# A change to a kernel

A Trainium2 kernel in raw Bass. Each change is traced through the code before it is run; then its result is given, and at the end why.

## The inputs

From the reference program:

~~~python
D_MODEL = 1024
BATCH = 1
SEQ = 256
DEPTH = 2
CHUNK = 64
HG_HEADS = 4
HG_DK = 128
HG_W = HG_HEADS * HG_DK
RET_HEADS = 4
RET_DK = 128
RET_DV = 256
RET_QK = RET_HEADS * RET_DK
RET_V = RET_HEADS * RET_DV
ML_HEADS = 4
ML_DK = 128
ML_DV = 256
ML_QK = ML_HEADS * ML_DK
ML_V = ML_HEADS * ML_DV
CONV_W = 4
D_FF = 4 * D_MODEL
EPS = 1e-6
GATE_CAP = 15.0
ROPE_BASE = 10000.0
N_EVEN = (DEPTH + 1) // 2
N_ODD = DEPTH // 2
EVEN_IN = 4 * HG_W + 2 * RET_QK + 2 * RET_V
EVEN_OUT = HG_W + RET_V
ODD_IN = 2 * ML_QK + 2 * ML_V + 2 * ML_HEADS
DEPTH_2 = 1
N_HEADS_ATTN = 8
HEAD_DIM = 64
ATTN_WIDTH = N_HEADS_ATTN * HEAD_DIM
MOBA_BLOCK = 256
MOBA_TOPK = 3
Q_CHUNK = 32
ROPE_THETA = 500000.0
ROT_DIM = HEAD_DIM // 4
CONV_WIDTH = 512
CONV_K = 3
N_BRANCH = 2
IN_COLS = 3 * ATTN_WIDTH + 3 * CONV_WIDTH + N_BRANCH * D_MODEL
N_GROUPS = 4
EXPERTS_PER_GROUP = 8
N_EXPERTS = N_GROUPS * EXPERTS_PER_GROUP
TOPK_IN_GROUP = 2
D_EXPERT = 512
MOE_BLOCK = 128
N_MOD = 6
def setup_inputs(seed=0):
    out = dict(first_inputs(seed))
    for name, value in second_inputs(seed + 1).items():
        if name != "x":
            out[name + "_2"] = value
    return out
def setup_inputs(seed=0):
    import zlib
    import numpy as np
    out = dict(_drawn_inputs(seed))
    spreads = {}
    factors = {'hg_lower_bound': 2.865,
     'od_conv_b': 6.742,
     'b_ada_2': 5.265,
     'g_norm1_2': 8.0,
     'g_norm2_2': 35.877,
     'g_q_2': 64.0,
     'g_k_2': 64.0,
     'conv_b_2': 64.0,
     'b_rg_2': 64.0,
     'b_re_2': 64.0,
     'w_pa_2': 3.709}
    for name, (base, spread) in spreads.items():
        noise = np.random.default_rng([zlib.crc32(name.encode()), seed]).standard_normal(out[name].shape)
        drawn = base * np.exp(spread * noise) if base else spread * noise
        out[name] = __import__('jax').numpy.asarray(drawn.astype(out[name].dtype))
    for name, factor in factors.items():
        out[name] = (out[name] * factor).astype(out[name].dtype)
    return out
~~~

## The kernel

This version passes the check below. Parts that the changes do not touch are left out, as marked.

~~~python
from contextlib import ExitStack
import numpy as np
import concourse.bass as bass
from concourse import mybir
F32 = mybir.dt.float32
ALU = mybir.AluOpType
ACT = mybir.ActivationFunctionType
AX = mybir.AxisListType
P = 128
T = 256
TT = T // P
D = 1024
# ... lines 13 to 15 left out
NB = 512
# ... lines 17 to 19 left out
QK = 128
AH, AD = 8, 64
NE, NG, EG, DE = 32, 4, 8, 512
# ... lines 23 to 27 left out
EV_IN, EV_OUT = 10, 3
MLP_B = 2 * (FF // NB)
OD_IN, OD_OUT = 6, 2
IN2, PA, PB, WO = 10, 1, 1, 2
B_EV_IN = 0
B_EV_OUT = B_EV_IN + EV_IN
B_MLP0 = B_EV_OUT + EV_OUT
B_OD_IN = B_MLP0 + MLP_B
B_OD_OUT = B_OD_IN + OD_IN
# ... lines 37 to 53 left out
C_STEP = C_PLACE + 64
C_KEEP = C_STEP + 8
M_LEV = 0
M_DEC = M_LEV + 8 * P
M_CS = M_DEC + 4 * 3 * P
M_END = M_CS + 4 * 64
R_G = 0
R_CW = 32
R_CB = 64
R_G1, R_G2 = 72, 80
R_CW2 = 88
R_CB2 = 100
R_C = 104
R_END = 112
PROJ_BLOCKS = ([B_EV_IN + b for b in range(EV_IN)] + [B_OD_IN + b for b in range(OD_IN)]
# ... lines 69 to 75 stand in the diff
MIX_OD = [(4, 0, 2048, 0), (6, 1, 2048, 0), (5, 0, 2560, 4), (7, 1, 2560, 4)]
Y_BLOCKS = [B_EV_OUT + EV_OUT - 1, B_OD_OUT + OD_OUT - 1]
NGRP = FF // NB
RELUS = 2 + 3 * (NGRP - 1)
ADA_PARTS = 2
AR_END = 14592
CAP = 32
GRP = 4
QUADS = NE // GRP
QB = 3 * GRP
MOE_BLOCKS = QUADS * QB
MOE_SLOTS = (10, 6, 7, 3, 1, 9, 5, 4, 2, 0, 8)
NSLOT = len(MOE_SLOTS)
def moe_block_slot(j):
    return MOE_SLOTS[j % NSLOT]
# ... lines 91 to 99 left out
def layer_phase(b):
    return (b >= B_MLP0) + (b >= B_OD_IN) + (b >= B_MLP1) + (b >= B_IN2)
def relus(l, g):
    return RELUS * l + 2 + 3 * g
def shape_constants():
# ... lines 105 to 127 left out
    mix[:, M_LEV:M_LEV + P] = s == t
    for n in range(7):
        m = 1 << n
        mix[:, M_LEV + (n + 1) * P:M_LEV + (n + 2) * P] = (
# ... lines 132 to 134 left out
        at = M_DEC + h * 3 * P
# ... lines 136 to 145 left out
def block_program(nc, A, out):
    ctx = ExitStack()
    with ctx:
        sems = {}
        def sem(name):
            if name not in sems:
                sems[name] = ctx.enter_context(nc.semaphore(name))
            return sems[name]
# ... lines 154 to 163 left out
        AR = sb("arena", P, AR_END)
# ... lines 165 to 177 left out
        PS = ctx.enter_context(nc.psum_tensor("PS", [P, 8, NB], F32))
        GB = PR[:, 0, 0:D]
        def ar(at, *shape):
            n = int(np.prod(shape))
            v = AR[:, at:at + n]
            if len(shape) == 1:
                return v
            names = "abcd"[:len(shape)]
            return v.rearrange(f"p ({' '.join(names)}) -> p {' '.join(names)}",
                               **{c: k for c, k in zip(names[:-1], shape[:-1])})
        K1 = 1024
        QT, KTT, BT = ar(0, 4, T), ar(K1, 4, T), ar(2 * K1, 4, T)
        EX = [ar((3 + i) * K1, K1) for i in range(2)]
        QS = [ar((5 + i) * K1, 4, T) for i in range(2)]
# ... lines 192 to 197 stand in the diff
        LB = ar(3 * K1, 3, 512)
        BO = ar(10 * K1, 512)
        LF = ar(5 * K1, 2, 512)
        RR = XN[:, :, :]
        RT = ar(0, 8, T)
        PT = ar(2 * K1, 4, 3 * P)
        HB = ar(4 * K1, 2 * K1)
        YT = ar(8 * K1, 12, T)
        CR = ar(11 * K1, 8 * (T + 3))
        CRv = CR.rearrange("p (a b) -> p a b", a=8)
        CT = ar(0, 8, T)
        HBW = ar(6 * K1, 4, 3 * P)
        GR = AR[0:4, 4 * K1:6 * K1].rearrange("p (a b) -> p a b", a=8)
        T2 = ar(0, 8, T)
# ... lines 212 to 225 left out
        AC = PRF[:, 2 * K1:5 * K1].rearrange("p (a b) -> p a b", a=ADA)
# ... lines 227 to 230 left out
        def product_sums(b):
            m = SEVEN.index(b)
# ... lines 233 to 241 left out
        def part_rows(b):
# ... lines 243 to 249 left out
            if b >= B_OD_IN:
# ... lines 251 to 275 left out
        def midb(ap, n):
            return ap.unsqueeze(1).to_broadcast([P, n, ap.shape[1]])
        def moe_slot(j):
# ... lines 279 to 287 left out
            if s == WSLOTS + 5:
                return AR[:, 2 * K1:2 * K1 + BW]
            at = AR_END - (WSLOTS + 4 - s) * BW
            return AR[:, at:at + BW]
# ... lines 292 to 318 left out
        def row_loads(queue, loads):
            for at, col, src in loads:
                queue.dma_start(ROWS[at:at + src.shape[0], col:col + P], src).then_inc(sem("rows_in"), 16)
# ... lines 322 to 336 left out
        def _(sp):
            def load(b, src):
# ... lines 339 to 341 left out
                sp.dma_start(W[:, s, :].rearrange("p (k n) -> p k n", n=src.shape[2]), src)\
# ... lines 343 to 347 left out
            def ld(name, dst, src):
                sp.dma_start(dst, src).then_inc(sem(name), 16)
# ... lines 350 to 352 left out
            def expert_load(j, at=slice(0, BW)):
                q, kind, x = j // QB, j % QB // GRP, j % GRP
                e = q * GRP + x
                src = (w1f[e * D:(e + 1) * D], w3f[e * D:(e + 1) * D], w2f[e * DE:(e + 1) * DE])[kind]
                sp.dma_start(moe_slot(j)[:, at], src.rearrange("(p k) n -> p (k n)", p=P)[:, at])\
                  .then_inc(sem(f"slot{moe_block_slot(j)}_full"), 16)
            for b in range(EV_IN):
# ... lines 360 to 362 left out
                elif b == 2:
                    row_loads(nc.sync, ROW_LOADS[1:])
                    ld("mix_in", MX, A["mix"])
                    ld("mix_in", CK[:, P:C_KEEP], A["keep"][:, P:C_KEEP])
# ... lines 367 to 370 left out
            def ada_load(l, i):
# ... lines 372 to 375 left out
                src = n_type(A["w_ada_2"][0], n // ADA_PARTS * NB)[:, k, :]
                sp.dma_start(AWH[i % len(AWH)], src).then_inc(sem(f"ada{i % len(AWH)}_full"), 16)
# ... lines 378 to 391 left out
            for b in range(OD_IN):
                load(B_OD_IN + b, n_type(A["od_w_in"][0], b * NB))
# ... lines 394 to 407 left out
            def last_load(x, half):
                e, at = NE - GRP + x, slice(half * NB, (half + 1) * NB)
                src = w2f[e * DE:(e + 1) * DE].rearrange("(p k) n -> p k n", p=P)
                dst = moe_slot(MOE_BLOCKS - GRP + x).rearrange("p (k n) -> p k n", k=4)
                sp.dma_start(dst[:, :, at], src[:, :, at]).then_inc(sem(f"last{half}_full"), 16)
# ... lines 413 to 435 left out
            sp.wait_ge(sem("part_sum"), len(SEVEN))
# ... lines 437 to 460 left out
        def _(pool):
# ... lines 462 to 475 left out
                                        ALU.add, ALU.add).then_inc(sem("mean_ready"), 1)
                pool.wait_ge(sem("mean_ready"), powers[0])
                nc.gpsimd.tensor_tensor(ST[:, at:at + 1], ST[:, at:at + 1], ST[:, 192:193], ALU.pow)\
                    .then_inc(sem("rstd_ready"), 1)
            def norm_powers(n):
                mean_power(0, None, "x_sq", 3 * n + 1)
                mean_power(1, 4, "x_sq", 3 * n + 3)
            def y_powers(r):
                mean_power(2, None, "y_sq", 3 * r + 1)
                mean_power(3, 5, "y_sq", 3 * r + 3)
            def gains(r, name, count):
                pool.wait_ge(sem(name), count)
                nc.gpsimd.dma_start(GB, A["norm_g"][r // 2, 1 + 2 * (r % 2)].partition_broadcast(P))\
                    .then_inc(sem("gain_in"), 16)
# ... lines 490 to 503 stand in the diff
            t1 = PR[:, 1, 0:512].rearrange("p (h d) -> p h d", h=8)
            t2 = PR[:, 1, 512:1024].rearrange("p (h d) -> p h d", h=8)
            steps = [0]
            def rope_step(out_, in0, in1, op):
                nc.gpsimd.tensor_tensor(out_, in0, in1, op).then_inc(sem("rope_step"), 1)
                steps[0] += 1
                pool.wait_ge(sem("rope_step"), steps[0])
            for tt in range(TT):
                cos = midb(MX[:, M_CS + tt * 64:M_CS + tt * 64 + 64], 8)
                sin = midb(MX[:, M_CS + 128 + tt * 64:M_CS + 128 + tt * 64 + 64], 8)
                x1, x2 = x[:, tt, :, 0, :], x[:, tt, :, 1, :]
                rope_step(t1, x1, cos, ALU.mult)
                rope_step(t2, x2, sin, ALU.mult)
                rope_step(r[:, tt, :, 0, :], t1, t2, ALU.subtract)
# ... lines 518 to 541 left out
        def _(pe):
# ... lines 543 to 564 left out
            def proj_block(b, norm=None):
                s, n = slot_of(b), proj_n[0]
                pe.wait_ge(sem(f"slot{s}_full"), fulls(b))
                if n >= 2:
                    pe.wait_ge(sem("proj_taken"), n - 1)
                for tt in range(TT):
                    if norm == 4:
                        pe.wait_ge(sem("hT_ready"), 16 + tt + 1)
                        pe.wait_ge(sem("hT_high"), tt + 1)
                    elif norm is not None:
                        pe.wait_ge(sem("hT_ready"), 4 * norm + 2 * tt + 2)
                    for k in range(KT):
                        last = mm(PS[:, 2 * (n % 2) + tt, :], HT[:, k, tt * P:(tt + 1) * P], wn(s)[:, k, :],
                                  start=(k == 0), stop=(k == KT - 1))
                last.then_inc(sem("block_used"), 1)
                proj_n[0] += 1
            def seven_block(b):
                s, n, m = slot_of(b), proj_n[0], SEVEN.index(b)
                w = wn(s)
                b11, t1, b21, b22 = w[:, 0:4, 0:T], w[:, 0:4, T:NB], w[:, 4:8, 0:T], w[:, 4:8, T:NB]
                t2, t3, t4 = product_sums(b)
                s1, s2, s3, s4 = row_sums(b)
                bank = 2 * (n % 2)
                x, z, y = PS[:, bank, 0:T], PS[:, bank + 1, 0:T], PS[:, bank + 1, T:NB]
                def product(at, lhs, rhs, first):
                    for k in range(4):
                        last = mm(at, lhs[:, k, :], rhs[:, k, :], start=(first and k == 0), stop=(k == 3),
                                  skip_group_check=not first)
                    return last
                pe.wait_ge(sem(f"slot{s}_full"), fulls(b))
                pe.wait_ge(sem("row_sums"), 1 + layer_phase(b))
                pe.wait_ge(sem("col_sums"), 2 * m + 1)
                pe.wait_ge(sem("proj_taken"), n - 1)
                product(x, HT[:, 0:4, 0:P], b11, True).then_inc(sem("proj_part"), 1)
                product(y, s1, t1, True).then_inc(sem("proj_part"), 1)
                pe.wait_ge(sem("part_read"), 4 * m + 1)
                product(x, s2, t2, False).then_inc(sem("proj_part"), 1)
                pe.wait_ge(sem("part_read"), 4 * m + 2)
                product(y, s4, b22, False)
                pe.wait_ge(sem("part_read"), 4 * m + 3)
                product(x, s3, t3, False).then_inc(sem("proj_part"), 1)
                product(z, HT[:, 4:8, 0:P], b21, True).then_inc(sem("proj_part"), 1)
                pe.wait_ge(sem("part_read"), 4 * m + 4)
                pe.wait_ge(sem("col_sums"), 2 * m + 2)
                product(x, HT[:, 4:8, P:T], t4, False).then_inc(sem("block_used"), 1)
                proj_n[0] += 1
# ... lines 611 to 656 left out
            proj_block(B_EV_IN, 0)
            seven_block(B_EV_IN + 1)
# ... lines 659 to 662 left out
            seven_block(B_EV_IN + 2)
# ... lines 664 to 669 left out
            nc.tensor.transpose(PS[:, 4, 0:R_END], ROWS[0:R_END, 0:P], IDN[0:R_END, 0:R_END])
            nc.tensor.transpose(PS[:, 5, 0:48], ROWS[0:48, P:2 * P], IDN[0:48, 0:48])\
                .then_inc(sem("cols_ready"), 1)
            seven_block(B_EV_IN + 3)
            pe.wait_ge(sem("mix_in"), 32)
            pe.wait_ge(sem("hg_lf"), 1)
            pe.wait_ge(sem("hg_kT"), 2)
            for tt in range(TT):
                for h in range(4):
                    last = mm(PS[:, 6 + tt, h * P:(h + 1) * P], LF[:, tt, h * P:(h + 1) * P],
                              CK[:, C_TRI:C_TRI + P], start=True, stop=True)
            last.then_inc(sem("hg_b_raw"), 1)
            def level(n):
                if n == 0:
                    pe.wait_ge(sem("hg_qT"), 2)
# ... lines 685 to 691 stand in the diff
                bank = 4 + 2 * (n % 2)
                if n == 8:
                    for h in range(4):
                        last = mm(PS[:, bank, h * P:(h + 1) * P], k[:, h, 0:P], q[:, h, P:T],
                                  start=True, stop=True)
                else:
                    for tt in range(TT):
                        for h in range(4):
                            last = mm(PS[:, bank + tt, h * P:(h + 1) * P], k[:, h, tt * P:(tt + 1) * P],
                                      q[:, h, tt * P:(tt + 1) * P], start=True, stop=True)
                last.then_inc(sem("hg_prod"), 1)
# ... lines 703 to 709 stand in the diff
                    level(n)
            seven_block(B_EV_IN + 8)
            pe.wait_ge(sem("hg_masked"), 8)
            pe.wait_ge(sem("hg_s01"), 1)
            for tt in range(TT):
                for h in range(4):
                    o = PS[:, 6 + tt, h * P:(h + 1) * P]
                    last = mm(o, SC[:, 4 * tt + h, :], PR[:, tt, 2 * NB + h * P:2 * NB + (h + 1) * P],
                              start=True, stop=(tt == 0))
                    if tt:
                        last = mm(o, S01[:, h, :], PR[:, 0, 2 * NB + h * P:2 * NB + (h + 1) * P],
                                  start=False, stop=True)
            last.then_inc(sem("mix_out"), 1)
            pe.wait_ge(sem("rope_done"), 1)
# ... lines 724 to 729 left out
            seven_block(B_EV_IN + 9)
# ... lines 731 to 741 left out
            def values(col, n, dens=None, tile0=None):
                pe.wait_ge(sem("score_p"), 4 * n)
                for tt in range(TT):
                    for h in range(4):
                        v = slice(col + h * RV_D, col + (h + 1) * RV_D)
                        o = PS[:, 4 + 2 * tt + h // 2, (h % 2) * RV_D:(h % 2 + 1) * RV_D]
                        parts = [(PT[:, h, 0:P], 0)] if tt == 0 else [(PT[:, h, P:2 * P], 0), (PT[:, h, 2 * P:3 * P], 1)]
                        for i, (left, st) in enumerate(parts):
                            last = mm(o, left, PR[:, st, v], start=(i == 0), stop=(i == len(parts) - 1))
                        if dens is not None:
                            for i, (left, st) in enumerate(parts):
                                last = mm(dens[:, tt, h:h + 1], left, ONE[:, 0:1],
                                          start=(i == 0), stop=(i == len(parts) - 1))
# ... lines 755 to 760 left out
            out_block(B_EV_OUT, YT, 0, True, False, tile1=[("proj_taken", EV_IN)])
# ... lines 762 to 765 left out
            def seven_up(l, g):
                b = MLP_BASES[l] + g
                s, m = slot_of(b), SEVEN.index(b)
# ... lines 769 to 785 left out
                pe.wait_ge(sem("col_sums"), 2 * m + 1)
# ... lines 787 to 795 left out
                pe.wait_ge(sem("col_sums"), 2 * m + 2)
# ... lines 797 to 843 left out
            proj_block(B_OD_IN, 2)
            seven_block(B_OD_IN + 1)
# ... lines 846 to 851 left out
            seven_block(B_OD_IN + 2)
            pe.wait_ge(sem("gates_taken"), 1)
            pe.wait_ge(sem("proj_taken"), EV_IN + 2)
# ... lines 855 to 858 left out
            seven_block(B_OD_IN + 3)
# ... lines 860 to 870 left out
            proj_block(B_OD_IN + 4)
            pe.wait_ge(sem("conv_done"), 1)
            scores(CT, (("wexp_in", 1),) * 4)
            pe.wait_ge(sem("proj_taken"), EV_IN + 5)
            values(1024, 2, dens=PS[:, 0:2, 0:4], tile0="mix_out")
            seven_block(B_OD_IN + 5)
            mixed_T(MIX_OD[:2], "od_y_half", (1, 2))
            pe.wait_ge(sem("mix_T"), 7)
            out_block(B_OD_OUT, YT, 0, True, False, tile1=[("mix_T", 8), ("proj_taken", EV_IN + OD_IN)])
# ... lines 880 to 886 left out
            E0 = EV_IN + OD_IN
            proj_block(B_IN2_AT[0], 4)
            for b in range(1, 4):
                seven_block(B_IN2_AT[b])
# ... lines 891 to 895 left out
            seven_block(B_IN2_AT[4])
# ... lines 897 to 907 left out
            seven_block(B_IN2_AT[5])
# ... lines 909 to 915 left out
            seven_block(B_IN2_AT[6])
# ... lines 917 to 928 left out
            seven_block(B_IN2_AT[7])
# ... lines 930 to 938 left out
            seven_block(B_IN2_AT[8])
            pe.wait_ge(sem("pa_taken"), 1)
            out_block(B_PB, YBT, 0, True, True, bank=4, mark=False)
            seven_block(B_IN2_AT[9])
# ... lines 943 to 1075 left out
        def _(act):
            a = nc.scalar.activation
            chain = [0]
            def link(ins):
                chain[0] += 1
                ins.then_inc(sem("act_step"), 1)
                act.wait_ge(sem("act_step"), chain[0])
            n_proj = [0]
            def evac(cols, func, scale=1.0):
                n = n_proj[0]
                act.wait_ge(sem("block_used"), PROJ_BLOCKS[n] + 1)
                src = PS[:, 2 * (n % 2):2 * (n % 2) + 2, :]
                a(PR[:, :, cols:cols + NB], src, func, scale=scale).then_inc(sem("proj_taken"), 1)
                n_proj[0] += 1
                act.wait_ge(sem("proj_taken"), n + 1)
# ... lines 1091 to 1094 left out
            def part(b, i):
                m, bank = SEVEN.index(b), part_bank(b)
                at = (0, 512, T, 768)[i]
                src = PS[:, bank + 1, T:NB] if i == 1 else PS[:, bank, 0:T]
                act.wait_ge(sem("proj_part"), 5 * m + i + 1)
                a(part_rows(b)[:, at:at + T], src, ACT.Copy).then_inc(sem("part_read"), 1)
            def parts(b):
                for i in range(4):
                    part(b, i)
            def finish(b, cols, func=ACT.Copy, scale=1.0):
                m, n = SEVEN.index(b), PROJ_BLOCKS.index(b)
                act.wait_ge(sem("part_sum"), m + 1)
                act.wait_ge(sem("block_used"), b + 1)
                last = a(PR[:, 1, cols:cols + T], PS[:, 2 * (n % 2), 0:T], func, scale=scale)
                if func != ACT.Copy or scale != 1.0:
                    top, low = PR[:, 0, cols:cols + NB], PR[:, 1, cols + T:cols + NB]
                    a(top, top, func, scale=scale)
                    last = a(low, low, func, scale=scale)
                last.then_inc(sem("proj_taken"), 1)
                n_proj[0] += 1
                act.wait_ge(sem("proj_taken"), n + 1)
# ... lines 1116 to 1133 left out
            evac(0, ACT.Silu)
            parts(B_EV_IN + 1)
            finish(B_EV_IN + 1, NB, ACT.Sigmoid)
            part(B_EV_IN + 2, 0)
            part(B_EV_IN + 2, 1)
            act.wait_ge(sem("hg_qT_raw"), 1)
            for tt in range(TT):
                a(QT[:, :, tt * P:(tt + 1) * P], PS[:, 4 + tt, :].rearrange("p (h t) -> p h t", h=4), ACT.Copy)\
                    .then_inc(sem("hg_qT"), 1)
            part(B_EV_IN + 2, 2)
            act.wait_ge(sem("hg_f"), 1)
            a(LF, PR[:, :, NB:2 * NB], ACT.Ln).then_inc(sem("hg_lf"), 1)
            part(B_EV_IN + 2, 3)
            part(B_EV_IN + 3, 0)
            part(B_EV_IN + 3, 1)
            finish(B_EV_IN + 2, 2 * NB)
            part(B_EV_IN + 3, 2)
            act.wait_ge(sem("cols_ready"), 2)
            link(a(GC[:, 8:R_END], PS[:, 4, 8:R_END], ACT.Copy))
            a(BC[:, :], PS[:, 5, 0:48], ACT.Copy).then_inc(sem("cols_taken"), 1)
            part(B_EV_IN + 3, 3)
            act.wait_ge(sem("hg_b_raw"), 1)
            for tt in range(TT):
                a(BT[:, :, tt * P:(tt + 1) * P], PS[:, 6 + tt, :].rearrange("p (h t) -> p h t", h=4), ACT.Copy)\
                    .then_inc(sem("hg_bT"), 1)
            finish(B_EV_IN + 3, 3 * NB, ACT.Silu)
            a(CS, GC[:, R_C:R_C + 8], ACT.Silu).then_inc(sem("c_silu"), 1)
            kinds = {4: (ACT.Copy, 1.0), 5: (ACT.Copy, QK ** -0.5), 6: (ACT.Copy, 1.0), 7: (ACT.Copy, 1.0)}
# ... lines 1162 to 1176 stand in the diff
                a(dst, src, ACT.Square).then_inc(sem(name), 1)
            squares(PS[:, 6:8, :], HB[:, 0:1024].rearrange("p (a b) -> p a b", a=2), "mix_out", 1, "mix_sq")
            for q in range(4):
                tt, half = q // 2, q % 2
                act.wait_ge(sem("ret_T_raw"), q + 1)
                a(RT[:, 4 * half:4 * half + 4, tt * P:(tt + 1) * P],
                  PS[:, 4 + half, :].rearrange("p (h t) -> p h t", h=4), ACT.Copy).then_inc(sem("ret_T"), 1)
            parts(B_EV_IN + 9)
            finish(B_EV_IN + 9, 9 * NB, ACT.Silu)
            def shifted_norm(n):
                for tt in range(TT):
                    act.wait_ge(sem("xT_ready"), 4 * n + 2 * tt + 2)
                    for k in range(4, KT):
                        last = a(HT[:, k, tt * P:(tt + 1) * P], PS[:, 5 + 2 * tt, (k - 4) * P:(k - 3) * P],
                                 ACT.Identity, bias=MC[:, 2 * (n - 4), k:k + 1], scale=GM[:, n - 4, k:k + 1])
# ... lines 1192 to 1202 left out
            def mlp(l, base):
# ... lines 1204 to 1207 left out
                def relu(dst, src):
                    a(dst, src, ACT.Relu).then_inc(sem("hid_relu"), 1)
# ... lines 1210 to 1216 left out
                for g in range(1, NGRP):
                    b = base + g
                    parts(b)
                    act.wait_ge(sem("block_used"), b + 1)
                    relu(HID[:, 4 * g:4 * g + 2, P:T], PS[:, part_bank(b), 0:T].rearrange("p (f t) -> p f t", f=2))
                    act.wait_ge(sem("part_sum"), SEVEN.index(b) + 1)
# ... lines 1223 to 1256 left out
            evac(0, ACT.Copy)
            parts(B_OD_IN + 1)
            finish(B_OD_IN + 1, NB)
# ... lines 1260 to 1268 left out
            parts(B_OD_IN + 2)
# ... lines 1270 to 1274 left out
            part(B_OD_IN + 3, 0)
            part(B_OD_IN + 3, 1)
            finish(B_OD_IN + 2, 2 * NB)
            act.wait_ge(sem("gate_dve"), 2)
            a(GR[:, 6, :], GR[:, 5, :], ACT.Exp, scale=-1.0).then_inc(sem("gates_done"), 1)
            part(B_OD_IN + 3, 2)
            part(B_OD_IN + 3, 3)
            finish(B_OD_IN + 3, 3 * NB)
# ... lines 1283 to 1286 left out
            evac(4 * NB, ACT.Sigmoid)
# ... lines 1288 to 1295 left out
            part(B_OD_IN + 5, 0)
            head_squares(1)
            for i in range(1, 4):
                part(B_OD_IN + 5, i)
            finish(B_OD_IN + 5, 5 * NB, ACT.Sigmoid)
# ... lines 1301 to 1306 left out
            evac(0, ACT.Copy)
            parts(IN[1])
            part(IN[2], 0)
            part(IN[2], 1)
            finish(IN[1], NB)
            for tt in range(TT):
                a(HB[:, tt * D:(tt + 1) * D], PR[:, tt, 0:D], ACT.Square).then_inc(sem("mix_sq"), 1)
            part(IN[2], 2)
            part(IN[2], 3)
            parts(IN[3])
            finish(IN[2], 2 * NB)
# ... lines 1318 to 1322 left out
            finish(IN[3], 3 * NB)
            parts(IN[4])
# ... lines 1325 to 1329 left out
            part(IN[5], 0)
            part(IN[5], 1)
            finish(IN[4], 4 * NB)
# ... lines 1333 to 1335 left out
            part(IN[5], 2)
# ... lines 1337 to 1340 left out
            part(IN[5], 3)
            for h in range(5, AH):
                logit_exps(h)
            finish(IN[5], 5 * NB)
# ... lines 1345 to 1348 left out
            parts(IN[6])
# ... lines 1350 to 1353 left out
            part(IN[7], 0)
            part(IN[7], 1)
            finish(IN[6], 6 * NB, ACT.Sigmoid)
            part(IN[7], 2)
            part(IN[7], 3)
# ... lines 1359 to 1366 left out
            finish(IN[7], 7 * NB, ACT.Sigmoid)
            for b in range(8, 10):
                parts(IN[b])
                finish(IN[b], b * NB, ACT.Sigmoid)
# ... lines 1371 to 1412 left out
        def _(dve):
            v = nc.vector
            chain = [0]
            def link(ins):
                chain[0] += 1
                ins.then_inc(sem("dve_step"), 1)
                dve.wait_ge(sem("dve_step"), chain[0])
            def tell(ins, name, value):
                ins.then_inc(sem(name), 1)
                dve.wait_ge(sem(name), value)
# ... lines 1423 to 1427 left out
            def norm(gain, shift=None):
# ... lines 1429 to 1435 left out
                for q in range(4):
                    tt, half = q // 2, q % 2
                    dst = HT[:, 4 * half:4 * half + 4, tt * P:(tt + 1) * P]
                    src = PS[:, 4 + q, :].rearrange("p (k t) -> p k t", k=4)
                    if shift is None:
                        dve.wait_ge(sem("xT_ready"), 4 * n + q + 1)
                        v.tensor_tensor(dst, src, colb(gain[:, 4 * half:4 * half + 4], P), ALU.mult)\
                            .then_inc(sem("hT_ready"), 1)
                    elif half == 0:
                        dve.wait_ge(sem("xT_ready"), 4 * n + q + 1)
                        for j in range(4):
                            k = 4 * half + j
                            last = v.tensor_scalar(dst[:, j, :], src[:, j, :], gain[:, k:k + 1], shift[:, k:k + 1],
# ... lines 1449 to 1451 left out
            def residual(r):
# ... lines 1453 to 1457 left out
                def added(tt, at, count):
                    tell(v.scalar_tensor_tensor(X[:, tt, at], XN[:, tt, at], ST[:, 2 + tt:3 + tt], X[:, tt, at],
# ... lines 1460 to 1483 left out
            def col_sums(b):
                m, s = SEVEN.index(b), slot_of(b)
                w = wn(s)
                b11, b12, b22 = w[:, 0:4, 0:T], w[:, 0:4, T:NB], w[:, 4:8, T:NB]
                t2, t3, _ = product_sums(b)
                dve.wait_ge(sem(f"slot{s}_full"), fulls(b))
                if m:
                    dve.wait_ge(sem("proj_part"), 5 * m - 4)
                link(v.tensor_tensor(t3, b22, b12, ALU.subtract))
                if m:
                    dve.wait_ge(sem("proj_part"), 5 * m - 2)
                link(v.tensor_tensor(t2, t3, b11, ALU.add))
                tell(v.tensor_tensor(b12, b12, b11, ALU.subtract), "col_sums", 2 * m + 1)
            def last_sum(b):
                m = SEVEN.index(b)
                t2, _, t4 = product_sums(b)
                if m:
                    dve.wait_ge(sem("proj_part"), 5 * m - 1)
                v.tensor_tensor(t4, wn(slot_of(b))[:, 4:8, 0:T], t2, ALU.subtract).then_inc(sem("col_sums"), 1)
            def part_sums(b, cols):
                m, n = SEVEN.index(b), PROJ_BLOCKS.index(b)
                c = part_rows(b)
                dve.wait_ge(sem("part_read"), 4 * m + 4)
                dve.wait_ge(sem("proj_part"), 5 * m + 5)
                link(v.tensor_tensor(PR[:, 0, cols:cols + NB], c[:, 0:NB], PS[:, 2 * (n % 2) + 1, :], ALU.add))
                tell(v.tensor_tensor(PR[:, 1, cols + T:cols + NB], c[:, NB:NB + T], c[:, NB + T:2 * NB], ALU.add),
                     "part_sum", m + 1)
# ... lines 1511 to 1518 left out
            def head_norm(src, sq, groups, width, g, gate, tmp, name, value, gate_at=None):
                v.tensor_reduce(ST[:, 16:16 + groups], sq, AX.X, ALU.add).then_inc(sem("sums_ready"), 1)
                rstd()
                link(v.tensor_tensor(tmp, src, colb(ST[:, 16:16 + groups], width), ALU.mult))
                link(v.tensor_tensor(tmp, tmp, midb(g, groups), ALU.mult))
# ... lines 1524 to 1526 left out
                for tt in range(TT):
                    tell(v.tensor_tensor(gate[tt], gate[tt], tmp[:, tt * half:(tt + 1) * half, :], ALU.mult),
# ... lines 1529 to 1535 left out
            tell(v.tensor_tensor(LB, LB, midb(BO, 3), ALU.subtract), "lb_shifted", 1)
            col_sums(B_EV_IN + 1)
            last_sum(B_EV_IN + 1)
# ... lines 1539 to 1542 left out
            link(v.tensor_tensor(BO, BO, LB[:, 0, :], ALU.mult))
            link(v.tensor_scalar(LB[:, 1, :], BO, -1.0, 1.0, ALU.mult, ALU.add))
            col_sums(B_EV_IN + 2)
            last_sum(B_EV_IN + 2)
            part_sums(B_EV_IN + 1, NB)
            dve.wait_ge(sem("proj_taken"), 2)
            F = PR[:, :, NB:2 * NB]
            link(v.tensor_tensor(F, F, midb(LB[:, 1, :], 2), ALU.mult))
            tell(v.tensor_tensor(F, F, midb(BO, 2), ALU.add), "hg_f", 1)
            col_sums(B_EV_IN + 3)
            last_sum(B_EV_IN + 3)
            part_sums(B_EV_IN + 2, 2 * NB)
            dve.wait_ge(sem("hg_fT_raw"), 1)
            for tt in range(TT):
                tell(v.tensor_scalar(KTT[:, :, tt * P:(tt + 1) * P],
# ... lines 1558 to 1570 stand in the diff
                    ev = ex.rearrange("p (n x m) -> p n x m", x=2, m=m)
                    groups = 1024 // (2 * m)
                    ref = bv[:, :, 0, m - 1:m].to_broadcast([P, groups, m])
                    if n == 7:
                        link(v.tensor_copy(ev[:, :, 1, :], bv[:, :, 1, :]))
                    else:
                        link(v.tensor_tensor(ev[:, :, 1, :], bv[:, :, 1, :], ref, ALU.subtract))
                    tell(v.tensor_tensor(ev[:, :, 0, :], ref, bv[:, :, 0, :], ALU.subtract), "hg_diff", n)
                else:
                    bv = BT.rearrange("p h (c m) -> p h c m", c=4)
                    ev = ex.rearrange("p (h c m) -> p h c m", h=4, c=4)
                    def end(c):
                        return bv[:, :, c, CH - 1:CH].to_broadcast([P, 4, CH])
                    link(v.tensor_copy(ev[:, :, 2, :], bv[:, :, 2, :]))
                    link(v.tensor_tensor(ev[:, :, 3, :], bv[:, :, 3, :], end(2), ALU.add))
                    link(v.tensor_tensor(ev[:, :, 1, :], end(1), bv[:, :, 1, :], ALU.subtract))
                    link(v.tensor_tensor(ev[:, :, 0, :], end(0), bv[:, :, 0, :], ALU.subtract))
                    tell(v.tensor_tensor(ev[:, :, 0, :], ev[:, :, 0, :], end(1), ALU.add), "hg_diff", n)
            def masked(n):
# ... lines 1590 to 1618 stand in the diff
            dve.wait_ge(sem("mix_sq"), 1)
            dve.wait_ge(sem("head_in"), 80)
            gate = [PR[:, tt, 1536:2048].rearrange("p (h d) -> p h d", h=4) for tt in range(TT)]
            dve.wait_ge(sem("proj_taken"), 4)
            head_norm(PS[:, 6:8, :].rearrange("p b (h d) -> p (b h) d", h=4),
                      HB[:, 0:1024].rearrange("p (g d) -> p g d", g=8), 8, HG_D, HN[:, 0:128], gate,
                      ar(6 * K1, 8, 128), "ev_y", 1)
            part_sums(B_EV_IN + 9, 9 * NB)
            for h in range(4):
                dve.wait_ge(sem("score_raw"), h + 1)
                tell(v.tensor_tensor(PT[:, h, :], PS[:, 4 + h, 0:3 * P],
                                     MX[:, M_DEC + h * 3 * P:M_DEC + (h + 1) * 3 * P], ALU.mult), "score_p", h + 1)
            dve.wait_ge(sem("mix_sq"), 2)
            gate = [PR[:, tt, 4096:5120].rearrange("p (h d) -> p h d", h=4) for tt in range(TT)]
            dve.wait_ge(sem("proj_taken"), 10)
# ... lines 1634 to 1659 left out
            def up_sums(l, g):
                b = MLP_BASES[l] + g
                m, c = SEVEN.index(b), part_rows(b).rearrange("p (f t) -> p f t", t=P)
# ... lines 1663 to 1666 left out
                tell(v.tensor_tensor(HID[:, 4 * g + 2:4 * g + 4, P:T], c[:, 4:6, :], c[:, 6:8, :], ALU.add),
                     "part_sum", m + 1)
            def ada_sums(l, i):
                buf, n = i % len(AWH), ADA * ADA_PARTS * l + i
                dve.wait_ge(sem(f"ada{buf}_full"), 16 * (ADA * ADA_PARTS // len(AWH) * l + i // len(AWH) + 1))
                acc, part = AC[:, i // ADA_PARTS, :], i % ADA_PARTS
                for k in range(KT // ADA_PARTS):
                    c = CS[:, part * (KT // ADA_PARTS) + k:part * (KT // ADA_PARTS) + k + 1]
                    if part == 0 and k == 0:
# ... lines 1676 to 1679 left out
            def mlp_rows(l, base):
# ... lines 1681 to 1689 left out
                tell(v.tensor_tensor(XN[:, 0, NB:D], XN[:, 0, NB:D], PS[:, 4, :], ALU.add), "y_rows", 3 * l + 1)
                dve.wait_ge(sem("y_part"), p0 + 6)
                link(v.tensor_tensor(YA1, YA1, PS[:, 5, :], ALU.add))
                tell(v.tensor_tensor(XN[:, 1, NB:D], YA1, PS[:, 3, :], ALU.add), "y_rows", 3 * l + 2)
                dve.wait_ge(sem("block_used"), base + MLP_B)
                tell(v.tensor_tensor(XN[:, 1, 0:NB], YA1, PS[:, 6, :], ALU.add), "y_rows", 3 * l + 3)
            def mlp(l, base):
# ... lines 1697 to 1699 left out
                col_sums(base + 1)
                last_sum(base + 1)
                for g in range(1, NGRP):
                    if g < NGRP - 1:
                        col_sums(base + g + 1)
                        last_sum(base + g + 1)
# ... lines 1706 to 1721 left out
            row_halves(B_OD_IN)
            col_sums(B_OD_IN + 1)
            last_sum(B_OD_IN + 1)
            dve.wait_ge(sem("gate_in"), 48)
            tell(v.tensor_scalar(G4[:, 2:4], G4[:, 0:2], 1.0 / GCAP, None, ALU.mult), "gate_dve", 1)
            link(v.memset(CRv[:, :, 0:3], 0.0))
            col_sums(B_OD_IN + 2)
            last_sum(B_OD_IN + 2)
            part_sums(B_OD_IN + 1, NB)
# ... lines 1731 to 1735 left out
            tell(v.tensor_tensor(GR[:, 5, :], GR[:, 1, :], GR[:, 4, :], ALU.add), "gate_dve", 2)
            col_sums(B_OD_IN + 3)
            last_sum(B_OD_IN + 3)
            part_sums(B_OD_IN + 2, 2 * NB)
# ... lines 1740 to 1750 left out
            part_sums(B_OD_IN + 3, 3 * NB)
# ... lines 1752 to 1761 left out
            for at in (0, T):
                link(v.tensor_tensor(HBW[:, :, at:at + P], HBW[:, :, at:at + P],
                                     midb(CK[:, C_CAU:C_CAU + P], 4), ALU.mult))
            for h in range(4):
                dve.wait_ge(sem("score_raw"), 4 + h + 1)
                tell(v.scalar_tensor_tensor(PT[:, h, :], PS[:, 4 + h, 0:3 * P], QK ** -0.5, HBW[:, h, :],
                                            ALU.mult, ALU.mult), "score_p", 4 + h + 1)
            col_sums(B_OD_IN + 5)
            last_sum(B_OD_IN + 5)
            tile = [HB[:, tt * D:(tt + 1) * D] for tt in range(TT)]
            for tt in range(TT):
# ... lines 1773 to 1780 left out
                tell(v.tensor_tensor(tile[tt].rearrange("p (g d) -> p g d", g=4),
                                     PS[:, 4 + 2 * tt:6 + 2 * tt, :].rearrange("p b (h d) -> p (b h) d", h=2),
                                     colb(den, RV_D), ALU.mult), "ml_o", tt + 1)
            for tt in range(TT):
# ... lines 1785 to 1787 left out
                link(v.tensor_tensor(heads, heads, midb(HN[:, 384:640], 4), ALU.mult))
            for half in range(2):
                if half:
                    part_sums(B_OD_IN + 5, 5 * NB)
                dve.wait_ge(sem("proj_taken"), EV_IN + 5 + half)
                for tt in range(TT):
                    gate = PR[:, tt, 2048 + half * NB:2560 + half * NB]
                    tell(v.tensor_tensor(gate, gate, tile[tt][:, half * NB:(half + 1) * NB], ALU.mult),
# ... lines 1796 to 1807 left out
            for b in range(1, 3):
                col_sums(IN[b])
                last_sum(IN[b])
            part_sums(IN[1], NB)
# ... lines 1812 to 1816 left out
            col_sums(IN[3])
            rstd()
            for tt in range(TT):
                if tt:
                    last_sum(IN[3])
                    part_sums(IN[2], 2 * NB)
# ... lines 1823 to 1825 left out
                for i in range(2):
                    link(v.tensor_tensor(qk[:, 8 * i:8 * i + 8, :], qk[:, 8 * i:8 * i + 8, :],
                                         midb(HN[:, 640 + 64 * i:704 + 64 * i], 8), ALU.mult))
                cos = midb(CK[:, C_CS2 + tt * 8:C_CS2 + tt * 8 + 8], 16)
                sin = midb(CK[:, C_CS2 + 16 + tt * 8:C_CS2 + 24 + tt * 8], 16)
# ... lines 1831 to 1839 left out
            E0 = EV_IN + OD_IN
            col_sums(IN[4])
            last_sum(IN[4])
            part_sums(IN[3], 3 * NB)
            col_sums(IN[5])
            last_sum(IN[5])
            part_sums(IN[4], 4 * NB)
            for h in range(AH):
                dve.wait_ge(sem("at_s_raw"), h + 1)
                tell(v.tensor_tensor(AS[:, h, :], PS[:, 4 + h % 4, 0:3 * P], CK[:, C_NEG:C_NEG + 3 * P], ALU.add),
                     "at_s", h + 1)
                if h % 4 == 3:
# ... lines 1852 to 1855 left out
                    tell(v.tensor_scalar(top, top, -(AD ** -0.5), None, ALU.mult), "at_max", h // 4 + 1)
            col_sums(IN[6])
            last_sum(IN[6])
            part_sums(IN[5], 5 * NB)
            dve.wait_ge(sem("proj_taken"), E0 + 6)
            link(v.memset(UTv[:, :, 0:2], 0.0))
            tell(v.tensor_tensor(PR[:, :, 1536:2048], PR[:, :, 1536:2048], PR[:, :, 2560:3072], ALU.mult),
# ... lines 1863 to 1865 left out
            col_sums(IN[7])
            last_sum(IN[7])
            part_sums(IN[6], 6 * NB)
            dve.wait_ge(sem("mix_out"), 5)
            tell(v.tensor_tensor(YA.rearrange("p t (h d) -> p (t h) d", h=AH),
                                 PS[:, 6:8, :].rearrange("p b (h d) -> p (b h) d", h=AH),
                                 colb(ST[:, 48:64], AD), ALU.mult), "ya_ready", 1)
            col_sums(IN[8])
            last_sum(IN[8])
            part_sums(IN[7], 7 * NB)
# ... lines 1876 to 1893 left out
            col_sums(IN[9])
            last_sum(IN[9])
            part_sums(IN[8], 8 * NB)
            dve.wait_ge(sem("block_used"), B_PB + 1)
            for half in range(2):
                if half:
                    part_sums(IN[9], 9 * NB)
# ... lines 1901 to 1903 left out
                tell(v.tensor_tensor(ga[half], ga[half], gb[half], ALU.add), "merged", half + 1)
            def gated_residual(pieces):
                for i, (tt, at, name, count) in enumerate(pieces):
# ... lines 1907 to 1909 left out
                    tell(v.tensor_tensor(X[:, tt, at], X[:, tt, at], XN[:, tt, at], ALU.add), "x_new", 13 + i)
# ... lines 1911 to 1919 left out
            link(v.tensor_tensor(L, PS[:, 4, 0:128].rearrange("p (t n) -> p t n", t=2)[:, :, 0:NG + NE],
                                 midb(RB[:, :], TT), ALU.add))
# ... lines 1922 to 1930 left out
            def first_max(x, width, mx, hot):
                link(v.tensor_reduce(mx, x, AX.X, ALU.max))
                link(v.tensor_tensor(hot, x, colb(mx, width), ALU.is_equal))
                link(v.tensor_tensor(hot, hot, midb(CK[:, C_FIRST:C_FIRST + width], TT), ALU.mult))
# ... lines 1935 to 1938 left out
            tell(v.tensor_tensor(ST[:, 72:80].rearrange("p (t g) -> p t g", t=TT), gl, colb(ST[:, 64:66], NG),
                                 ALU.subtract), "r_rows", 1)
            sel = st(64, TT, EG, NG)
            for tt in range(TT):
                link(v.tensor_tensor(sel[:, tt, :, :], el[:, tt, :, :].rearrange("p g e -> p e g"),
                                     midb(hg[:, tt, :], EG), ALU.mult))
# ... lines 1945 to 1950 left out
            tell(v.tensor_tensor(ST[:, 96:98], ST[:, 68:70], ST[:, 66:68], ALU.subtract), "r_rows", 2)
            link(v.tensor_tensor(st(384, TT, EG), h1, h2, ALU.add))
            for tt in range(TT):
                link(v.tensor_tensor(SEL[:, tt, :].rearrange("p (g e) -> p g e", g=NG), colb(hg[:, tt, :], EG),
                                     midb(st(384, TT, EG)[:, tt, :], NG), ALU.mult))
# ... lines 1956 to 1978 left out
            for tt in range(TT):
                link(v.tensor_tensor(CWC[:, tt, :].rearrange("p (g e) -> p g e", g=NG), colb(hg[:, tt, :], EG),
                                     midb(h1[:, tt, :], NG), ALU.mult))
# ... lines 1982 to 2031 left out
def kernel(**inputs):
# ... lines 2033 to 2040 left out
    for name, a in arrays.items():
        A[name[3:]] = nc.dram_tensor(name, a.shape, F32, kind="ExternalInput").ap()
# ... lines 2043 to 2046 left out
~~~

## The check

Each version is built for the chip and then run in the instruction-level simulator with its race detector on. The run must end, and the outputs must be finite and agree with the reference within bounds. A version can fail by a data race, a semaphore race, a deadlock, NaN or inf, wrong values, a read of memory that it has not written, or a refusal by the build. The simulator fills memory that was never written with NaN and refuses most reads of bytes that still belong to an earlier tile.

## Change 1, to the kernel above

~~~diff
--- before.py
+++ after.py
@@ -69,7 +69,7 @@
                + B_IN2_AT)
 MLP_BASES = (B_MLP0, B_MLP1)
 UPS = [[base + g for g in range(1, FF // NB)] for base in MLP_BASES]
-SEVEN = ([B_EV_IN + b for b in (1, 2, 3, 8, 9)] + UPS[0] + [B_OD_IN + b for b in (1, 2, 3, 5)]
+SEVEN = ([B_EV_IN + b for b in range(1, EV_IN)] + UPS[0] + [B_OD_IN + b for b in (1, 2, 3, 5)]
          + UPS[1] + B_IN2_AT[1:])
 SUM_BUFS = ((0, 2, 3), (3, 0, 2), (2, 3, 0))
 MIX_EV = [(6, 0, 1536, 0), (7, 1, 1536, 0), (4, 0, 4096, 4), (5, 0, 4608, 8), (6, 1, 4096, 4), (7, 1, 4608, 8)]
@@ -192,6 +192,11 @@
         KS = [ar((7 + i) * K1, 4, T) for i in range(2)]
         SC = ar(9 * K1, 8, P)
         TMP = ar(10 * K1, K1)
+        def level_half(v, n, side):
+            if n == 8:
+                return v[:, :, side * P:(side + 1) * P]
+            m = 1 << (n - 1)
+            return v.rearrange("p h (n x m) -> p (h n) x m", x=2, m=m)[:, :, side, :]
         ROWS = ar(9 * K1, 2 * P)
         S01 = ar(11 * K1, 4, P)
         MX = ar(11 * K1 + 512, M_END)
@@ -490,14 +495,6 @@
             nc.gpsimd.memset(ST[:, 192:224], -0.5).then_inc(sem("half_ready"), 1)
             pool.wait_ge(sem("half_ready"), 1)
             norm_powers(0)
-            pool.wait_ge(sem("hg_kT"), 2)
-            pool.wait_ge(sem("mix_in"), 32)
-            for n in range(8):
-                pool.wait_ge(sem("hg_exp"), n + 1)
-                if n >= 2:
-                    pool.wait_ge(sem("hg_prod"), n)
-                nc.gpsimd.tensor_tensor(KS[n % 2], KTT, EX[n % 2].rearrange("p (a b) -> p a b", a=4),
-                                        ALU.mult).then_inc(sem("hg_ks"), 1)
             pool.wait_ge(sem("proj_taken"), 6)
             x = PR[:, :, 2048:3072].rearrange("p t (h x d) -> p t h x d", x=2, d=64)
             r = RR.rearrange("p t (h x d) -> p t h x d", x=2, d=64)
@@ -685,7 +682,6 @@
                     q, k = QT, KTT
                 else:
                     pe.wait_ge(sem("hg_qs"), n)
-                    pe.wait_ge(sem("hg_ks"), n)
                     q, k = QS[(n - 1) % 2], KS[(n - 1) % 2]
                 if n >= 2:
                     pe.wait_ge(sem("hg_masked"), n - 1)
@@ -703,7 +699,7 @@
             pe.wait_ge(sem("cols_taken"), 2)
             level(0)
             for b, levels in ((4, (1, 2)), (5, (3, 4)), (6, (5, 6)), (7, (7, 8))):
-                proj_block(B_EV_IN + b)
+                seven_block(B_EV_IN + b)
                 if b == 4:
                     pe.wait_ge(sem("hg_bT"), 2)
                 for n in levels:
@@ -1162,15 +1158,32 @@
             def level_exp(n):
                 act.wait_ge(sem("hg_diff"), n)
                 a(EX[(n - 1) % 2], EX[(n - 1) % 2], ACT.Exp).then_inc(sem("hg_exp"), 1)
-            def even_evac(b):
-                evac(b * NB, *kinds[b])
-            for levels, b in (((1, 2, 3, 4), 4), ((5, 6), 5), ((7, 8), 6), ((), 7)):
-                for n in levels:
-                    level_exp(n)
-                even_evac(b)
+            for b, levels in ((4, (1, 2, 3, 4)), (5, (5, 6)), (6, (7, 8)), (7, ())):
+                at = B_EV_IN + b
+                if b > 4:
+                    part(at, 0)
+                    part(at, 1)
+                    finish(at - 1, (b - 1) * NB, *kinds[b - 1])
+                    part(at, 2)
+                    for n in levels:
+                        level_exp(n)
+                    part(at, 3)
+                else:
+                    level_exp(1)
+                    part(at, 0)
+                    level_exp(2)
+                    part(at, 1)
+                    part(at, 2)
+                    level_exp(3)
+                    part(at, 3)
+                    level_exp(4)
+            part(B_EV_IN + 8, 0)
+            part(B_EV_IN + 8, 1)
+            finish(B_EV_IN + 7, 7 * NB, *kinds[7])
             act.wait_ge(sem("hg_prod"), 9)
             a(S01, PS[:, 4, :].rearrange("p (h t) -> p h t", h=4), ACT.Copy).then_inc(sem("hg_s01"), 1)
-            parts(B_EV_IN + 8)
+            part(B_EV_IN + 8, 2)
+            part(B_EV_IN + 8, 3)
             finish(B_EV_IN + 8, 8 * NB, ACT.Silu)
             def squares(src, dst, wait, v, name):
                 act.wait_ge(sem(wait), v)
@@ -1558,13 +1571,13 @@
                                      PS[:, 6 + tt, :].rearrange("p (h t) -> p h t", h=4),
                                      -1.0, 1.0, ALU.mult, ALU.add), "hg_kT", tt + 1)
             part_sums(B_EV_IN + 3, 3 * NB)
+            col_sums(B_EV_IN + 4)
+            last_sum(B_EV_IN + 4)
             dve.wait_ge(sem("hg_bT"), 2)
             dve.wait_ge(sem("hg_qT"), 2)
             dve.wait_ge(sem("mix_in"), 32)
             def diffs(n):
                 ex = EX[(n - 1) % 2]
-                if n >= 3:
-                    dve.wait_ge(sem("hg_ks"), n - 2)
                 if n <= 7:
                     m = 1 << (n - 1)
                     bv = BT.rearrange("p h (n x m) -> p (h n) x m", x=2, m=m)
@@ -1590,29 +1603,46 @@
                 dve.wait_ge(sem("hg_prod"), n + 1)
                 bank = 4 + 2 * (n % 2)
                 src = PS[:, bank:bank + 2, :].rearrange("p b (h t) -> p (b h) t", h=4)
-                mask = midb(MX[:, M_LEV + n * P:M_LEV + (n + 1) * P], 8)
                 if n == 0:
+                    mask = midb(MX[:, M_LEV:M_LEV + P], 8)
                     tell(v.tensor_tensor(SC, src, mask, ALU.mult), "hg_masked", 1)
                 else:
-                    t = TMP.rearrange("p (g t) -> p g t", g=8)
-                    link(v.tensor_tensor(t, src, mask, ALU.mult))
-                    tell(v.tensor_tensor(SC, SC, t, ALU.add), "hg_masked", n + 1)
+                    mask = midb(MX[:, M_LEV + n * P:M_LEV + (n + 1) * P].bitcast(mybir.dt.uint32), 8)
+                    tell(v.copy_predicated(SC, mask, src), "hg_masked", n + 1)
+            def level_rows(n):
+                i = (n - 1) % 2
+                ex = EX[i].rearrange("p (a b) -> p a b", a=4)
+                dve.wait_ge(sem("hg_exp"), n)
+                if n >= 3:
+                    dve.wait_ge(sem("hg_prod"), n - 1)
+                link(v.tensor_tensor(level_half(KS[i], n, 0), level_half(KTT, n, 0), level_half(ex, n, 0), ALU.mult))
+                tell(v.tensor_tensor(level_half(QS[i], n, 1), level_half(QT, n, 1), level_half(ex, n, 1), ALU.mult),
+                     "hg_qs", n)
+            def next_sums(b):
+                col_sums(B_EV_IN + b)
+                last_sum(B_EV_IN + b)
             diffs(1)
             diffs(2)
             masked(0)
-            for n in range(1, 9):
-                dve.wait_ge(sem("hg_exp"), n)
-                if n >= 3:
-                    dve.wait_ge(sem("hg_prod"), n - 1)
-                tell(v.tensor_tensor(QS[(n - 1) % 2], QT, EX[(n - 1) % 2].rearrange("p (a b) -> p a b", a=4),
-                                     ALU.mult), "hg_qs", n)
-                if n + 2 <= 8:
-                    diffs(n + 2)
-                if n == 8:
-                    col_sums(B_EV_IN + 8)
-                    last_sum(B_EV_IN + 8)
-                if n >= 2:
-                    masked(n - 1)
+            level_rows(1)
+            diffs(3)
+            level_rows(2)
+            diffs(4)
+            next_sums(5)
+            part_sums(B_EV_IN + 4, 4 * NB)
+            for b in (5, 6, 7):
+                n = 2 * b - 9
+                masked(n)
+                masked(n + 1)
+                level_rows(n + 2)
+                if n + 4 <= 8:
+                    diffs(n + 4)
+                level_rows(n + 3)
+                if n + 5 <= 8:
+                    diffs(n + 5)
+                next_sums(b + 1)
+                part_sums(B_EV_IN + b, b * NB)
+            masked(7)
             col_sums(B_EV_IN + 9)
             last_sum(B_EV_IN + 9)
             part_sums(B_EV_IN + 8, 8 * NB)
~~~

### Trace

1. Hunks in order.
 - SEVEN: even blocks 4 to 7 join. Every later `m` shifts by 4 (block 8 from 3 to 7).
 - `level_half` is added: a view of one side of each group of `KS`, `QS`, `KTT`, `QT`, `EX`.
 - Pool: the `hg_ks` loop goes, and with it the waits on `hg_kT`, `mix_in`, `hg_exp`, `hg_prod`.
 - PE: the `hg_ks` wait goes; `proj_block` becomes `seven_block` for blocks 4 to 7.
 - ACT: evacuations become `part`/`finish`, interleaved with `level_exp`.
 - DVE: sums for blocks 4 to 7, `copy_predicated` into `SC`, half-width `level_rows`, new order.

2. Counters under the new SEVEN. Blocks 1 to 9 have m = 0 to 8. `seven_block` raises `proj_part` five times (x, y, s2·t2, s3·t3, z) and `part` raises `part_read` four times. Block 4 (m=3) waits `col_sums` 7 and 8 and `part_read` 13 to 16, while `part_sums` waits `part_read` 16 and `proj_part` 20. All follow from `SEVEN.index`. The SP wait on `part_sum` uses `len(SEVEN)`.

3. First trip: can it deadlock? `col_sums(4)` waits `proj_part` 11 and 13, `last_sum(4)` 14; `part_sums` of block 3 already waited for 15. DVE then does diffs 1, diffs 2 and masked(0), which needs `hg_prod` 1 from level 0. ACT does exp 1, part(4,0), exp 2, part 1, part 2, exp 3, part 3, exp 4. Exp 3 needs diffs(3), which follows `level_rows(1)` and needs only `hg_exp` 1. Exp 4 needs `level_rows(2)`, so only `hg_exp` 2. `next_sums(5)` waits `proj_part` 16, 18, 19, all reachable once parts 0 to 2 are read. No cycle here.

4. Middle trip, b=5. PE issues levels 1 and 2 (`hg_qs` 1 and 2, `hg_masked` 1), then block 5 with `proj_taken` 4, which `finish` of block 3 supplies. DVE's masked(1) and masked(2) need `hg_prod` 2 and 3. Rows 3 need `hg_exp` 3 and `hg_prod` 2; diffs 5, rows 4 and diffs 6 follow. ACT reads parts 0 and 1, finishes block 4 (`part_sum` 4, `block_used` 5), reads part 2, then does exps 5 and 6 and part 3. None waits on a later step of its own chain.

5. Last trip, b=7. masked(5) and masked(6) need `hg_prod` 6 and 7; rows 7 and 8 follow, then the sums for block 8 and `part_sums` for 7. PE level 8 waits `hg_qs` 8 and `hg_masked` 7, which masked(6) supplies. ACT reads block 8's first two parts, finishes block 7, then waits `hg_prod` 9; PE issued level 8 before block 8. masked(7) gives `hg_masked` 8. The order is free of deadlock.

6. Does an overwrite race a reader? `level_rows(n)` waits `hg_prod` n-1, so level n-2 has finished with the same `KS`/`QS` buffer. `diffs(n)` rewrites `EX` after `level_rows(n-2)`, whose `link` and `tell` wait for completion. The dropped `hg_ks` wait had protected Pool's read of `EX`, and Pool no longer reads it. `hg_qs` now covers `KS` too, because DVE waits for the `KS` write before the `QS` write.

7. Does rope on Pool lose its ordering? It reads `MX` at `M_CS`. `proj_taken` 6 comes from `finish` of block 5, which waits `part_sum` 5. DVE raised that after `dve.wait_ge(sem("mix_in"), 32)`. `t1` and `t2` overwrite `PR[:, 1, 0:1024]`; its transposes were consumed through `hg_qT_raw` and `hg_fT_raw` before that point. The chain of semaphores orders both.

8. Part buffers: `part_rows` and `product_sums` are left out, so their addresses stay open. The distance is safe if they alternate by parity: part(6,0) comes after `finish` of block 4, as part(3,0) comes after `finish` of block 1. The shift of 4 keeps parity.

9. `copy_predicated` operands: `mask` is SBUF bits of 1.0 or 0.0, `src` is the only PSUM tensor input, and the output is SBUF. Shapes are [128, 8, 128]. Level masks are disjoint, so replacing equals adding.

10. Do the matmuls read only written halves? For n=1, m=1: `KS[0]` gets the even columns and `QS[0]` the odd ones. `level` still passes `k[:, h, tt * P:(tt + 1) * P]` and `q[:, h, tt * P:(tt + 1) * P]`, all 128 columns. At n=2 (m=2) `KS[1]` gets columns 0,1,4,5,…; columns 2,3,6,7,… stay as they were. Level 8 is sound, since it reads exactly `k[:, h, 0:P]` and `q[:, h, P:T]`.

11. Who wrote the other halves before? `QS[0]` is 5K1 to 6K1 and holds `LF`. `QS[1]`, `KS[0]`, `KS[1]` are 6K1 to 9K1. Printed names there are `HBW`, `T2`-like later views, `YT` (8K1) and the head-norm `tmp` at 6K1, all used later. `LB` (3K1), `BO` (10K1), `ROWS` (9K1) and `BT` (2K1) lie outside. The old code filled these buffers: Pool wrote all of `KS` and DVE all of `QS`. No memset replaces that. Omitted lines could write there, but no printed line does.

12. Effect: out[s,t] takes column s of K and column t of Q, so every entry the mask selects is sound, and `copy_predicated` keeps NaN out of `SC`. The values are therefore protected. The PE read itself is not: level 1 reads odd columns of `KS[0]` that are unwritten, NaN fill in the simulator, and writes NaN products to PSUM.

13. Weighing: ordering, counts and values hold. The one fault on every schedule is the level 1 matmul reading `KS[0]` columns that nothing printed has written. It is met before any output. The remaining doubt is an unseen earlier writer of 6K1 to 9K1. The forecast is a read of unwritten memory.

Verdict before the run: it reads memory that it has not written, or goes out of bounds (chance of passing: 42 in 100).

### Result

The version read memory that it had not written, or went out of bounds.

~~~text
RuntimeError: Attempt to read data for sbuf tensor arena (id: 10) accessed memory that's partially uninitialized
~~~

## Trying a fix

Steps 10 to 12 found it: the "partially uninitialized" read in `arena` fits level 1's full-width read of `KS[0]`, half filled. `KS[1]` and `QS[1]` share the slip; `LF` filled `QS[0]`. One fill of 6K1 to 9K1 before `level_rows(1)` supplies the missing halves.

~~~diff
--- before.py
+++ after.py
@@ -1625,4 +1625,6 @@
             diffs(2)
             masked(0)
+            dve.wait_ge(sem("hg_exp"), 1)
+            link(v.memset(ar(6 * K1, 3 * K1), 0.0))
             level_rows(1)
             diffs(3)
~~~

The fill covers `QS[1]`, `KS[0]` and `KS[1]` exactly, and `link` completes it before `hg_qs` 1 lets PE read. Later levels overwrite halves and leave finite values, which the masks discard. The `hg_exp` 1 wait is one that `level_rows(1)` makes anyway, so no cycle is added. The remaining risks are a hidden user of that range and the unprinted addresses of the part buffers and product sums. Chance of passing: 84 in 100.

The patched version passed the check.

The patched version passed; it was not run on a chip. The patch removes the unwritten read: every column that levels 1 to 7 read is now defined, and the half-width products and `copy_predicated` stay. It quiets the check and is not expected to change any result, since the filled values reach only products that the masks are meant to discard. The fill stands in DVE's chain between the `hg_exp` 1 wait and `level_rows(1)`. That wait, which `level_rows(1)` repeats, was not tested apart from the fill.

## Why change 1 failed

The deciding rule comes from the check: an operand of an ordinary matmul, as in `level`, may not include bytes that were never written, whatever later becomes of the products. Before change 1, the Pool loop wrote each `KS` buffer whole and DVE each `QS` buffer whole before a level read them.

A chip would likely be unharmed (not run): with `lhsT.T @ rhs`, the Trainium skill's definition on the tensor engine page, each entry takes one column of each operand, and `copy_predicated` takes only masked entries, which by the intended level masks pair written columns (part of the mask code is left out).

The trace in hindsight. The forecast was right. Steps 10 and 11 decided it.

Step 11 lists "`T2`-like later views" at 6K1 to 9K1; `T2` is `ar(0, 8, T)`, 0 to 2K1. Step 12 says level 1 "writes NaN products to PSUM"; the message shows a read refused. Step 13 calls the level 1 read of `KS[0]` the one fault; level 2 would read unwritten columns of `KS[1]` and `QS[1]` too, and the repair covers all three buffers.

Step 8 rests on left-out `part_rows` and `product_sums`, step 9's disjoint masks on partly left-out lines. The failing run together with the pass after a fill of 6K1 to 9K1 settles step 13's doubt about an unseen earlier writer: none had filled all that the levels read. The patched version supports, on the simulator, the counts and ordering of steps 2 to 7.

To carry over. When a change narrows an elementwise write to part of a buffer, compare it with the full extent each later matmul reads, and look for an earlier writer of the remainder in each rotating buffer, even where a mask discards those products.
